# A change to a kernel

A Trainium2 kernel in Tile. Each change is traced through the code before it is run; then its result is given, and at the end why.

## The inputs

From the reference program:

~~~python
D_MODEL = 1024
BATCH = 1
SEQ = 512
DEPTH = 1
PLE_DIM = 256
D_FF = 4 * D_MODEL
EPS = 1e-6
RET_HEADS = 4
RET_DK = 128
RET_DV = 256
RET_CHUNK = 128
RET_QK = RET_HEADS * RET_DK
RET_V = RET_HEADS * RET_DV
ATT_PATTERNS = ((128, 1), (512, 4), (2048, 16))
N_GROUPS = len(ATT_PATTERNS)
ATT_HEADS = 4
ATT_HD = 128
ATT_W = ATT_HEADS * ATT_HD
ROPE_THETA = 10000.0
N_BRANCH = 2
IN_SIZES = (RET_QK, RET_QK, RET_V, RET_V,
            N_GROUPS * ATT_W, N_GROUPS * ATT_W, N_GROUPS * ATT_W,
            N_BRANCH * D_MODEL)
D_IN = int(sum(IN_SIZES))
IN_OFFSETS = tuple(int(o) for o in np.cumsum(IN_SIZES)[:-1])
kernel_name = "hybrid_gated_retention_dilated_attn_block"
_drawn_inputs = setup_inputs
def setup_inputs(seed: int = 0) -> dict:
    key = jax.random.key(seed)
    ks = jax.random.split(key, 20)
    f32 = jnp.float32
    def nrm(k, shape, scale):
        return jax.random.normal(k, shape, f32) * scale
    def gain(k, shape):
        return 1.0 + 0.02 * jax.random.normal(k, shape, f32)
    return {
        "x": nrm(ks[0], (BATCH, SEQ, D_MODEL), 1.0),
        "p": nrm(ks[1], (DEPTH, BATCH, SEQ, PLE_DIM), 1.0),
        "w_in": nrm(ks[2], (DEPTH, D_MODEL, D_IN), D_MODEL ** -0.5),
        "b_gate": nrm(ks[3], (DEPTH, N_BRANCH * D_MODEL), 0.01),
        "g_mix": gain(ks[4], (DEPTH, D_MODEL)),
        "q_gain": gain(ks[5], (DEPTH, N_GROUPS, ATT_HD)),
        "k_gain": gain(ks[6], (DEPTH, N_GROUPS, ATT_HD)),
        "ret_gn": gain(ks[7], (DEPTH, RET_V)),
        "w_ret_out": nrm(ks[8], (DEPTH, RET_V, D_MODEL), RET_V ** -0.5),
        "w_att_out": nrm(ks[9], (DEPTH, ATT_W, D_MODEL), ATT_W ** -0.5),
        "w_o": nrm(ks[10], (DEPTH, D_MODEL, D_MODEL), D_MODEL ** -0.5),
        "g_mlp": gain(ks[11], (DEPTH, D_MODEL)),
        "w_up": nrm(ks[12], (DEPTH, D_MODEL, D_FF), D_MODEL ** -0.5),
        "w_down": nrm(ks[13], (DEPTH, D_FF, D_MODEL), D_FF ** -0.5),
        "g_ple": gain(ks[14], (DEPTH, D_MODEL)),
        "w_ple_proj": nrm(ks[15], (DEPTH, PLE_DIM, D_MODEL), PLE_DIM ** -0.5),
        "w_ple_gate": nrm(ks[16], (DEPTH, D_MODEL, D_MODEL), D_MODEL ** -0.5),
    }
def setup_inputs(seed=0):
    import zlib
    import numpy as np
    out = dict(_drawn_inputs(seed))
    spreads = {}
    factors = {'b_gate': 28.29,
     'g_mix': 4.202,
     'q_gain': 39.781,
     'k_gain': 39.525,
     'ret_gn': 21.755,
     'g_mlp': 12.223,
     'g_ple': 200.0,
     'p': 8.0,
     'w_ple_proj': 8.0,
     'w_ple_gate': 8.0}
    for name, (base, spread) in spreads.items():
        noise = np.random.default_rng([zlib.crc32(name.encode()), seed]).standard_normal(out[name].shape)
        drawn = base * np.exp(spread * noise) if base else spread * noise
        out[name] = __import__('jax').numpy.asarray(drawn.astype(out[name].dtype))
    for name, factor in factors.items():
        out[name] = (out[name] * factor).astype(out[name].dtype)
    return out
~~~

## The kernel

This version passes the check below.

~~~python
from contextlib import ExitStack
import numpy as np
import concourse.bacc as bacc
import concourse.bass as bass
import concourse.tile as tile
from concourse import mybir
from concourse.bass_utils import run_bass_kernel_spmd
from concourse.masks import make_identity
F32 = mybir.dt.float32
F32R = mybir.dt.float32r
AF = mybir.ActivationFunctionType
ALU = mybir.AluOpType
AX = mybir.AxisListType
P = 128
S = 512
D = 1024
NT = S // P
KD = D // P
DFF = 4 * D
NF = DFF // 512
H = 4
HD = 128
NG = 3
DIL = 4
EPS = 1e-6
SCALE = HD ** -0.5
NEG = -3.0e38
WARM = 12
RQ, RK, RV, RG = 0, 512, 1024, 2048
AQ, AK, AV = 3072, 4608, 6144
GR, GA = 7680, 8704
def shape_constants():
    f = np.float32
    pos = np.arange(S, dtype=f)
    lin = np.arange(64, dtype=f) * f(1 / 63)
    ret = (1 / (10000.0 ** lin.astype(np.float64)).astype(f)).astype(f)
    rope = np.power(10000.0, (-np.arange(0, HD, 2, dtype=f) / f(HD)).astype(np.float64)).astype(f)
    cst = np.zeros((2, S, 2, HD), f)
    for n, fr in enumerate((rope, ret)):
        ang = (pos[:, None] * fr[None]).astype(np.float64)
        c, s = np.cos(ang).astype(f), np.sin(ang).astype(f)
        cst[n, :, 0] = np.concatenate([c, c], 1)
        cst[n, :, 1] = np.concatenate([-s, s], 1)
    i, j = np.arange(P)[:, None], np.arange(P)[None]
    mask = np.full((P, 4 * P), NEG, f)
    mask[:, 0:P][j >= i] = 0.0
    mask[:, P : 2 * P][j <= i] = 0.0
    mask[:, 2 * P : 3 * P][j <= i] = 0.0
    mask[:, 3 * P :][(j <= i) & ((i - j) % 4 == 0)] = 0.0
    log_g = np.log1p(-np.exp2(-5.0 - np.arange(H, dtype=np.float64)))
    d = np.arange(S)[None] - np.arange(P)[:, None]
    dec = np.exp(log_g[:, None, None] * np.maximum(d, 0)[None]) * (HD ** -0.5)
    dec = np.where(d[None] >= 0, dec, 0.0).astype(f)
    return {"c_rot": cst.reshape(2 * S, 2 * HD), "c_mask": mask, "c_dec": dec}
def R(ap):
    return ap.bitcast(F32R)
class Block:
    def __init__(self, ctx, tc, a):
        self.tc, self.nc, self.a = tc, tc.nc, a
        pool = lambda n, b, **k: ctx.enter_context(tc.tile_pool(name=n, bufs=b, **k))
        self.const = pool("const", 1)
        self.wraw = pool("wraw", 3)
        self.wsp = pool("wsp", 4)
        self.bigp = pool("bigp", 16)
        self.tmpp = pool("tmpp", 12)
        self.tabp = pool("tabp", 4)
        self.sm = pool("sm", 8)
        self.psg = pool("psg", 4, space=bass.MemoryType.PSUM)
        self.psa = pool("psa", 4, space=bass.MemoryType.PSUM)
        self.dram = pool("dram", 1, space=bass.MemoryType.DRAM)
        self.n = 0
        self.ev = 0
        self.clock = 0
        self.queue = []
        self.done = set()
        self.plan, self.raws, self.loaded, self.used = [], [], [], 0
    def later(self, lag, fn, key=None):
        self.queue.append((self.clock + lag, fn, key))
    def pop(self, i):
        _, fn, key = self.queue.pop(i)
        fn()
        if key is not None:
            self.done.add(key)
    def tick(self):
        self.clock += 1
        for i, (ready, _, _) in enumerate(self.queue):
            if ready <= self.clock:
                self.pop(i)
                return
    def force(self, key):
        while key not in self.done:
            self.pop(0)
    def nm(self, s):
        self.n += 1
        return f"{s}{self.n}"
    def big(self, s="b"):
        return self.bigp.tile([P, 4, 512], F32, tag="big", name=self.nm(s))
    def tmp(self, s="t"):
        return self.tmpp.tile([P, 512], F32, tag="tmp", name=self.nm(s))
    def small(self, w, s="s"):
        return self.sm.tile([P, w], F32, tag=f"sm{w}", name=self.nm(s))
    def bank(self, s="pa"):
        return self.psa.tile([P, 512], F32, tag="psa", name=self.nm(s))
    def gbank(self, s="pg"):
        return self.psg.tile([P, 512], F32, tag="psg", name=self.nm(s))
    def evac(self, out, in_):
        self.ev ^= 1
        if self.ev:
            self.nc.scalar.activation(out, in_, AF.Copy)
        else:
            self.nc.vector.tensor_copy(out, in_)
    AHEAD = 2
    def plan_rows(self, w, c0, nk, r0=0):
        for u in range(nk // 2):
            self.plan.append((w[r0 + 256 * u : r0 + 256 * (u + 1), c0 : c0 + 512], 2 * u if w is self.w_in else None))
    def plan_cols(self, w, c0, nk):
        for u in range(nk // 4):
            self.plan.append((w[512 * u : 512 * (u + 1), c0 : c0 + 256], 4 * u if w is self.w_in else None))
    def fetch(self, n):
        while len(self.raws) < min(len(self.plan), n):
            src, g0 = self.plan[len(self.raws)]
            raw = self.wraw.tile([P, 1024], F32, tag="raw", name=self.nm("raw"))
            k = src.shape[0] // P
            raw = raw.rearrange("p (k n) -> p k n", k=k)
            self.nc.sync.dma_start(raw, src.rearrange("(k p) n -> p k n", p=P))
            self.raws.append((raw, g0))
    def ahead(self, n):
        while len(self.loaded) < min(len(self.plan), self.used + n):
            self.fetch(len(self.loaded) + 1)
            self.loaded.append(self.split_unit(*self.raws[len(self.loaded)]))
    def units(self, n):
        self.ahead(n + (self.AHEAD if self.used else 0))
        out = self.loaded[self.used : self.used + n]
        self.used += n
        return out
    def split_unit(self, raw, g0):
        nc = self.nc
        k = raw.shape[1]
        hi = self.wsp.tile([P, 1024], F32, tag="whi", name=self.nm("whi")).rearrange("p (k n) -> p k n", k=k)
        lo = self.wsp.tile([P, 1024], F32, tag="wlo", name=self.nm("wlo")).rearrange("p (k n) -> p k n", k=k)
        if g0 is None:
            nc.scalar.activation(R(hi), raw, AF.Copy)
            nc.vector.tensor_tensor(R(lo), raw, hi, op=ALU.subtract)
        else:
            for i in range(k):
                g = self.gcol[:, g0 + i : g0 + i + 1]
                nc.scalar.activation(R(hi[:, i]), raw[:, i], AF.Copy, scale=g)
                nc.vector.scalar_tensor_tensor(R(lo[:, i]), raw[:, i], g, hi[:, i], op0=ALU.mult, op1=ALU.subtract)
        return R(hi), R(lo)
    def mm3(self, ps, sh, sl, mh, ml, first, last):
        t = self.nc.tensor
        t.matmul(ps, sh, mh, start=first, stop=False)
        t.matmul(ps, sh, ml, start=False, stop=False)
        t.matmul(ps, sl, mh, start=False, stop=last)
    def rows_gemm(self, act, nk, consume, perm=False, group=2, need=None, wave=None):
        banks = [None] * NT
        nu = nk // 2
        if wave is not None:
            us = []
            def part(t, u):
                if u == 0:
                    banks[t] = self.gbank()
                wh, wl = us[u]
                for k in range(2):
                    kk = 2 * u + k
                    sh, sl = self.stat(act, kk, t, perm)
                    self.mm3(banks[t], sh, sl, wh[:, k], wl[:, k], kk == 0, kk == nk - 1)
                if u == nu - 1:
                    consume(t, banks[t])
            for m in range(NT):
                with ExitStack() as st:
                    pass
                    wave(m)
                    us += self.units(1)
                    if m < NT - 1:
                        for t in range(m):
                            part(t, m)
                    self.force(("h", m, 1))
                    if m < NT - 1:
                        for u in range(m + 1):
                            part(m, u)
            for t in range(NT - 1):
                part(t, NT - 1)
            for u in range(nu):
                part(NT - 1, u)
            return
        for u0 in range(0, nu, group):
            us = self.units(min(group, nu - u0))
            for t in range(NT):
                if need is not None:
                    need(t)
                if u0 == 0:
                    banks[t] = self.gbank()
                for u, (wh, wl) in enumerate(us):
                    for k in range(2):
                        kk = 2 * (u0 + u) + k
                        sh, sl = self.stat(act, kk, t, perm)
                        self.mm3(banks[t], sh, sl, wh[:, k], wl[:, k], kk == 0, kk == nk - 1)
                    if u0 + u < nu - 1:
                        self.tick()
                if u0 + len(us) == nu:
                    consume(t, banks[t])
                    self.tick()
    def stat(self, act, k, t, perm):
        out = []
        for part in act:
            c = part[k // 4][:, k % 4]
            out.append(R(c.rearrange("p (l r) -> p r l", r=DIL)[:, t] if perm else c[:, t * P : (t + 1) * P]))
        return out
    def cols_gemm(self, act, nk, consume):
        banks = [self.gbank(), self.gbank()]
        nu = nk // 4
        us = self.units(nu)
        for n in range(2):
            for u, (wh, wl) in enumerate(us):
                for k in range(4):
                    kk = 4 * u + k
                    c = slice(n * P, (n + 1) * P)
                    self.mm3(banks[n], wh[:, k, c], wl[:, k, c],
                             R(act[0][kk // 4][:, kk % 4]), R(act[1][kk // 4][:, kk % 4]),
                             kk == 0, kk == nk - 1)
                    if kk == nk - 1:
                        consume(n, banks[n])
                    if k % 2:
                        self.tick()
    def rstd(self, ss, w, count):
        v, r = self.small(w, "v"), self.small(w, "r")
        self.nc.vector.tensor_scalar(v, ss, 1.0 / count, EPS, op0=ALU.mult, op1=ALU.add)
        self.nc.gpsimd.tensor_tensor(r, v, self.mhalf[:, :w], op=ALU.pow)
        return r
    def split_T(self, src, t, gcol, c, dst):
        nc = self.nc
        for part in src:
            n = part.shape[1] // P
            ps = self.bank("pt")
            for k in range(n):
                nc.tensor.transpose(ps[:, k * P : (k + 1) * P], part[:, k * P : (k + 1) * P], self.ident)
            for k in range(n):
                if gcol is None:
                    break
                i, o = ps[:, k * P : (k + 1) * P], slice(t * P, (t + 1) * P)
                kk = c + k
                g = gcol(kk)
                hi, lo = dst[0][kk // 4][:, kk % 4, o], dst[1][kk // 4][:, kk % 4, o]
                nc.scalar.activation(R(hi), i, AF.Copy, scale=g)
                nc.vector.scalar_tensor_tensor(R(lo), i, g, hi, op0=ALU.mult, op1=ALU.subtract)
            if gcol is None:
                pv = ps.rearrange("p (k t) -> p k t", k=4)
                hi, lo = (d[c // 4][:, :, t * P : (t + 1) * P] for d in dst)
                nc.scalar.activation(R(hi), pv, AF.Copy)
                nc.vector.tensor_tensor(R(lo), pv, hi, op=ALU.subtract)
            c += n
    def norm_T(self, x, t, goff, dst, key, lag):
        nc = self.nc
        ss = self.small(2, "ss")
        for h in range(2):
            j = self.tmp("j")
            nc.scalar.activation(j, x[:, h * 512 : (h + 1) * 512], AF.Square, accum_out=ss[:, h : h + 1])
        s1 = self.small(1, "s1")
        nc.vector.tensor_tensor(s1, ss[:, 0:1], ss[:, 1:2], op=ALU.add)
        r = self.rstd(s1, 1, D)
        for h in range(2):
            y = self.tmp("y")
            nc.vector.tensor_scalar(y, x[:, h * 512 : (h + 1) * 512], r, None, op0=ALU.mult)
            gain = None if goff is None else lambda k: self.gcol[:, goff + k : goff + k + 1]
            self.later(lag, lambda y=y, h=h: self.split_T([y], t, gain, 4 * h, dst), (key, t, h))
    def new_act(self, nbig, s):
        return ([self.big(s + "h") for _ in range(nbig)], [self.big(s + "l") for _ in range(nbig)])
    def setup(self):
        nc, a = self.nc, self.a
        rows = self.const.tile([48, P], F32, name="rows")
        names = ("g_mix", "ret_gn", "g_mlp", "g_ple", "b_gate")
        def row_loads(ns):
            for n in ns:
                o, k = 8 * names.index(n), a[n].shape[1] // P
                nc.sync.dma_start(rows[o : o + k], a[n][0].rearrange("(k p) -> k p", p=P))
        row_loads(names[:1])
        self.x_tiles = []
        xb = [self.big("x") for _ in range(2)]
        for t in range(NT):
            v = xb[t // 2].rearrange("p (t c) n -> p t (c n)", t=2)[:, t % 2]
            for h in range(2):
                c = slice(h * 512, (h + 1) * 512)
                nc.sync.dma_start(v[:, c], a["x"][0, t * P : (t + 1) * P, c])
            self.fetch(min(t + 1, 3))
            self.x_tiles.append(v)
        self.ident = self.const.tile([P, P], F32, name="ident")
        make_identity(nc, self.ident)
        warm = self.tmp("warm")
        nc.vector.memset(warm, 0.0)
        wb, wps = warm.bitcast(mybir.dt.bfloat16), self.bank("warm")
        for _ in range(WARM):
            nc.tensor.matmul(wps, wb[:, :P], wb[:, :512], start=True, stop=True)
        self.mhalf = self.const.tile([P, H], F32, name="mhalf")
        nc.gpsimd.memset(self.mhalf, -0.5)
        self.gcol = self.const.tile([P, 48], F32, name="gcol")
        def turn(lo, hi):
            ps = self.bank()
            nc.tensor.transpose(ps[:, lo:hi], rows[lo:hi], self.ident[lo:hi, lo:hi])
            nc.vector.tensor_copy(self.gcol[:, lo:hi], ps[:, lo:hi])
        turn(0, 8)
        row_loads(names[1:])
        self.turn_rows = lambda: turn(0, 48)
        self.rot_c = self.big("rotc")
        rc = self.rot_c.rearrange("p (s u) (v e) -> p s (u v) e", s=2, v=2)
        for s in range(2):
            nc.sync.dma_start(rc[:, s], a["c_rot"][s * S : (s + 1) * S].rearrange("(t p) e -> p t e", p=P))
        self.rc = rc
        mg = self.big("mg")
        self.mask = mg[:, 0]
        nc.sync.dma_start(self.mask, a["c_mask"])
        gv = mg.rearrange("p a b -> p (a b)")[:, 512:].rearrange("p (n w) -> p n w", n=4)
        for n, name in enumerate(("q_gain", "k_gain")):
            g = a[name][0]
            nc.sync.dma_start(gv[:, 2 * n], bass.AP(tensor=g.tensor, offset=g.offset, ap=[[0, P], [1, NG * HD]]))
            for half in range(2):
                nc.sync.dma_start(
                    gv[:, 2 * n + 1].rearrange("p (g e) -> p g e", g=NG)[:, :, half * 64 : half * 64 + 64],
                    bass.AP(tensor=g.tensor, offset=g.offset + 64 * (1 - half), ap=[[0, P], [HD, NG], [1, 64]]))
        self.gains = gv
    def rotate(self, zn, C, Sn):
        nc = self.nc
        t1, t2, o = self.tmp("ro"), self.tmp("ro"), self.tmp("ro")
        v4 = lambda ap: ap.rearrange("p (h e) -> p h e", h=H)
        bc = lambda ap, w: ap.unsqueeze(1).to_broadcast([P, H, w])
        nc.gpsimd.tensor_tensor(v4(t1), v4(zn), bc(C, HD), op=ALU.mult)
        for half in range(2):
            o0, i0 = half * 64, 64 - half * 64
            nc.vector.tensor_tensor(v4(t2)[:, :, o0 : o0 + 64], v4(zn)[:, :, i0 : i0 + 64],
                                    bc(Sn[:, o0 : o0 + 64], 64), op=ALU.mult)
        nc.vector.tensor_tensor(o, t1, t2, op=ALU.add)
        return o
    def heads_T(self, rots, perm, lag):
        out = self.big("hT")
        def head(h):
            ps = self.bank("ph")
            for t in range(NT):
                self.nc.tensor.transpose(ps[:, t * P : (t + 1) * P], rots[t][:, h * HD : (h + 1) * HD], self.ident)
            if perm:
                self.evac(out[:, h].rearrange("p (r l) -> p r l", r=DIL), ps.rearrange("p (l r) -> p r l", r=DIL))
            else:
                self.evac(out[:, h], ps)
        for h in range(H):
            self.later(lag, lambda h=h: head(h))
        return out
    def tables(self, g, n):
        C = self.tabp.tile([P, NT, HD], F32, tag="tab", name=self.nm("C"))
        Sn = self.tabp.tile([P, NT, HD], F32, tag="tab", name=self.nm("S"))
        for o, part, gi in ((C, 0, 2 * n), (Sn, 1, 2 * n + 1)):
            self.nc.gpsimd.tensor_tensor(
                o, self.rc[:, 0, :, part * HD : (part + 1) * HD],
                self.gains[:, gi, g * HD : (g + 1) * HD].unsqueeze(1).to_broadcast([P, NT, HD]), op=ALU.mult)
        return C, Sn
    def att_proj(self, g, n, **kw):
        nc = self.nc
        C, Sn = self.tables(g, n)
        rots = []
        def consume(t, ps):
            ss = self.small(H, "ss")
            j = self.tmp("j")
            for h in range(H):
                c = slice(h * HD, (h + 1) * HD)
                nc.scalar.activation(j[:, c], ps[:, c], AF.Square, accum_out=ss[:, h : h + 1])
            r = self.rstd(ss, H, HD)
            zn = self.tmp("zn")
            nc.vector.tensor_tensor(zn.rearrange("p (h e) -> p h e", h=H), ps.rearrange("p (h e) -> p h e", h=H),
                                    r.unsqueeze(2).to_broadcast([P, H, HD]), op=ALU.mult)
            rots.append(self.rotate(zn, C[:, t], Sn[:, t]))
        self.rows_gemm(self.hT, KD, consume, **kw)
        return self.heads_T(rots, g > 0, 8)
    def v_proj(self, perm):
        v = self.big("v")
        self.rows_gemm(self.hT, KD, lambda t, ps: self.evac(v[:, t], ps), perm=perm)
        return v
    def softmax(self, sc, w, nh, mask, m, l):
        nc = self.nc
        s, e = self.tmp("sm"), self.tmp("se")
        sv = s[:, : nh * w].rearrange("p (h e) -> p h e", h=nh)
        nc.vector.tensor_tensor(sv, sc[:, : nh * w].rearrange("p (h e) -> p h e", h=nh),
                                mask.unsqueeze(1).to_broadcast([P, nh, w]), op=ALU.add)
        nc.vector.tensor_reduce(m, sv, axis=AX.X, op=ALU.max)
        nb = self.small(nh, "nb")
        nc.vector.tensor_scalar(nb, m, -SCALE, None, op0=ALU.mult)
        for h in range(nh):
            c = slice(h * w, (h + 1) * w)
            nc.scalar.activation(e[:, c], s[:, c], AF.Exp, bias=nb[:, h : h + 1], scale=SCALE,
                                 accum_out=l[:, h : h + 1])
        return e
    def transpose4(self, e):
        ps = self.bank("pe")
        for k in range(4):
            self.nc.tensor.transpose(ps[:, k * P : (k + 1) * P], e[:, k * P : (k + 1) * P], self.ident)
        pT = self.tmp("pT")
        self.evac(pT, ps)
        return pT
    def attention(self, g, **kw):
        nc = self.nc
        qT = self.att_proj(g, 0, **kw)
        if g == 0:
            self.later(4, self.turn_rows)
        kT = self.att_proj(g, 1)
        v = self.v_proj(g > 0)
        oT = self.big("oT")
        st = self.const.tile([P, NT, 2, H], F32, name=f"st{g}")
        def scores(r):
            m, l = st[:, r, 0], st[:, r, 1]
            rs = slice(r * P, (r + 1) * P)
            es, pTs = [], []
            wide = g == 0 and r > 0
            if not wide:
                sc = self.bank("sc")
                for h in range(H):
                    nc.tensor.matmul(sc[:, h * P : (h + 1) * P], qT[:, h, rs], kT[:, h, rs], start=True, stop=True)
                es.append(self.softmax(sc, P, H, self.mask[:, 128 * (g + 1) : 128 * (g + 2)], m, l))
            else:
                for hp in range(2):
                    sc = self.bank("sc")
                    for h in range(2):
                        nc.tensor.matmul(sc[:, h * 256 : (h + 1) * 256], qT[:, 2 * hp + h, rs],
                                         kT[:, 2 * hp + h, (r - 1) * P : (r + 1) * P], start=True, stop=True)
                    hs = slice(2 * hp, 2 * hp + 2)
                    es.append(self.softmax(sc, 256, 2, self.mask[:, 0:256], m[:, hs], l[:, hs]))
            for e in es:
                self.later(6, lambda e=e: pTs.append(self.transpose4(e)))
            self.later(10, lambda: values(r, wide, pTs), ("att", g, r))
        def values(r, wide, pTs):
            po = self.bank("po")
            for h in range(H):
                if wide:
                    blocks = [(r - 1 + b, pTs[h // 2][:, (2 * (h % 2) + b) * P : (2 * (h % 2) + b + 1) * P])
                              for b in range(2)]
                else:
                    blocks = [(r, pTs[0][:, h * P : (h + 1) * P])]
                for b, (vt, pt) in enumerate(blocks):
                    nc.tensor.matmul(po[:, h * P : (h + 1) * P], v[:, vt, h * HD : (h + 1) * HD], pt,
                                     start=b == 0, stop=b == len(blocks) - 1)
            pv = po.rearrange("p (h i) -> p h i", h=H)
            if g > 0:
                self.evac(oT[:, :, r * P : (r + 1) * P], pv)
            else:
                ov = oT.rearrange("p h (q a l) -> p h q a l", q=DIL, a=NT)
                self.evac(ov[:, :, :, r], pv.rearrange("p h (l q) -> p h q l", q=DIL))
        for r in range(NT):
            self.later(2, lambda r=r: scores(r))
        return oT, st
    def to_strided(self, st):
        nc = self.nc
        d = self.dram.tile([S, 2 * H], F32, name="st_dram")
        nc.sync.dma_start(d.rearrange("(a u) c -> u a c", u=P), st.rearrange("p a k h -> p a (k h)"))
        out = self.const.tile([P, NT, 2, H], F32, name="st0p")
        nc.sync.dma_start(out.rearrange("p r k h -> p (r k h)"), d.rearrange("(l r) c -> l (r c)", r=DIL))
        return out
    def merge(self, groups, oh, ol):
        nc = self.nc
        groups[0] = (groups[0][0], self.to_strided(groups[0][1]))
        t3 = lambda s: self.sm.tile([P, NT, H], F32, tag="sm16", name=self.nm(s))
        M, den = t3("M"), None
        ms = [st[:, :, 0] for _, st in groups]
        ls = [st[:, :, 1] for _, st in groups]
        nc.vector.tensor_tensor(M, ms[0], ms[1], op=ALU.max)
        M2 = t3("M")
        nc.vector.tensor_tensor(M2, M, ms[2], op=ALU.max)
        es = []
        for g in range(NG):
            d, e, w = t3("d"), t3("e"), t3("w")
            nc.vector.tensor_tensor(d, ms[g], M2, op=ALU.subtract)
            nc.scalar.activation(e, d, AF.Exp, scale=SCALE)
            nc.vector.tensor_tensor(w, e, ls[g], op=ALU.mult)
            es.append(e)
            if den is None:
                den = w
            else:
                n = t3("n")
                nc.vector.tensor_tensor(n, den, w, op=ALU.add)
                den = n
        inv = t3("inv")
        nc.vector.reciprocal(inv, den)
        cs = []
        for g in range(NG):
            c = t3("c")
            nc.vector.tensor_tensor(c, es[g], inv, op=ALU.mult)
            cs.append(c)
        accs = [None] * H
        nat = lambda ap: ap.rearrange("p (l r) -> p r l", r=DIL)
        def weigh(h, g):
            self.force(("att", g, NT - 1))
            ps = self.bank("pc")
            for r in range(DIL):
                nc.tensor.transpose(ps[:, r * P : (r + 1) * P],
                                    cs[g][:, r, h : h + 1].to_broadcast([P, P]), self.ident)
            t = self.tmp("mt")
            nc.vector.tensor_tensor(t, groups[g][0][:, h], ps, op=ALU.mult)
            if g == 0:
                accs[h] = t
                return
            n = self.tmp("mt")
            nc.gpsimd.tensor_tensor(n, accs[h], t, op=ALU.add)
            accs[h] = n
            if g == NG - 1:
                av = n.rearrange("p (r l) -> p r l", r=DIL)
                nc.scalar.activation(R(nat(oh[:, h])), av, AF.Copy)
                nc.vector.tensor_tensor(R(nat(ol[:, h])), av, nat(oh[:, h]), op=ALU.subtract)
        for h in range(H):
            for g in range(NG):
                self.later(8, lambda h=h, g=g: weigh(h, g), ("O", h, g))
    def ret_proj(self):
        rots = []
        def consume(t, ps):
            z = self.tmp("rz")
            self.nc.scalar.activation(z, ps, AF.Copy)
            rots.append(self.rotate(z, self.rc[:, 1, t, :HD], self.rc[:, 1, t, HD:]))
        self.rows_gemm(self.hT, KD, consume)
        return self.heads_T(rots, False, 7)
    def retention(self):
        nc = self.nc
        dec = self.big("dec")
        nc.sync.dma_start(dec, self.a["c_dec"].rearrange("h p c -> p h c"))
        qT = self.ret_proj()
        kT = self.ret_proj()
        A = ([], [])
        for pr in range(2):
            v = self.v_proj(False)
            G = self.big("G")
            def consume(t, ps):
                s = self.tmp("sg")
                nc.scalar.activation(s, ps, AF.Sigmoid)
                nc.vector.tensor_tensor(G[:, t], s, ps, op=ALU.mult)
            self.rows_gemm(self.hT, KD, consume)
            for part in A:
                part.append(self.big("A"))
            for hh in range(2):
                self.ret_head(2 * pr + hh, qT, kT, v, G, dec, A)
        return A
    def ret_head(self, h, qT, kT, v, G, dec, A):
        nc = self.nc
        c = slice((h % 2) * 256, (h % 2) * 256 + 256)
        sT = []
        def scores(j):
            w = S - j * P
            sc = self.bank("rs")
            nc.tensor.matmul(sc[:, :w], kT[:, h, j * P : (j + 1) * P], qT[:, h, j * P :], start=True, stop=True)
            t = self.tmp("rsT")
            nc.vector.tensor_tensor(t[:, :w], sc[:, :w], dec[:, h, :w], op=ALU.mult)
            sT.append(t)
        def values(i):
            y = self.bank("ry")[:, :256]
            ss = self.small(1, "ss")
            for j in range(i + 1):
                nc.tensor.matmul(y, sT[j][:, (i - j) * P : (i - j + 1) * P], v[:, j, c], start=j == 0, stop=j == i)
            At = self.tmp("At")
            nc.scalar.activation(At[:, 256:], y, AF.Square, accum_out=ss)
            r = self.rstd(ss, 1, 256)
            nc.vector.scalar_tensor_tensor(At[:, :256], y, r, G[:, i, c], op0=ALU.mult, op1=ALU.mult)
            self.later(3, lambda: self.split_T([At[:, :256]], i, lambda k: self.gcol[:, 8 + k : 9 + k], 2 * h, A),
                       ("A", h, i))
        for j in range(NT):
            self.later(0, lambda j=j: scores(j))
        for i in range(NT):
            self.later(2, lambda i=i: values(i))
    def mix(self, A, O):
        nc = self.nc
        mx = self.new_act(2, "m")
        for c in range(0, 4, 2):
            parts = {}
            for br, act, nk, bo in (("a", O, H, 40), ("r", A, KD, 32)):
                for cc in (c, c + 1):
                    sg = []
                    def gate(n, ps):
                        s = self.tmp("gs")
                        b = bo + 2 * cc + n
                        nc.scalar.activation(s, ps, AF.Sigmoid, bias=self.gcol[:, b : b + 1])
                        sg.append(s)
                    def branch(n, ps):
                        t = self.tmp("gt")
                        nc.vector.tensor_tensor(t, sg[n], ps, op=ALU.mult)
                        kk = 2 * cc + n
                        if br == "a":
                            parts[kk] = t
                            return
                        m = self.tmp("gm")
                        nc.gpsimd.tensor_tensor(m, t, parts[kk], op=ALU.add)
                        hi, lo = mx[0][kk // 4][:, kk % 4], mx[1][kk // 4][:, kk % 4]
                        nc.scalar.activation(R(hi), m, AF.Copy)
                        nc.vector.tensor_tensor(R(lo), m, hi, op=ALU.subtract)
                    self.cols_gemm(self.hT, KD, gate)
                    for h in range(H):
                        if br == "a":
                            self.force(("O", h, NG - 1))
                        else:
                            for i in range(NT):
                                self.force(("A", h, i))
                    self.cols_gemm(act, nk, branch)
        return mx
    def plan_mix(self):
        for c in range(0, 4, 2):
            for gate, w, nk in ((GA, self.a["w_att_out"][0], H), (GR, self.a["w_ret_out"][0], KD)):
                for cc in (c, c + 1):
                    self.plan_cols(self.w_in, gate + 256 * cc, KD)
                    self.plan_cols(w, 256 * cc, nk)
    def tail(self, mx):
        nc, a = self.nc, self.a
        xb = [self.big("x1") for _ in range(2)]
        xs = [xb[t // 2].rearrange("p (t c) n -> p t (c n)", t=2)[:, t % 2] for t in range(NT)]
        for t in range(NT):
            nc.sync.dma_start(xs[t], a["x"][0, t * P : (t + 1) * P])
        def add(half):
            def f(t, ps):
                v = xs[t][:, half * 512 : (half + 1) * 512]
                nc.vector.tensor_tensor(v, v, ps, op=ALU.add)
            return f
        pT = self.big("pT")
        for t in range(NT):
            pt = self.tmp("p")
            nc.sync.dma_start(pt[:, :256], a["p"][0, 0, t * P : (t + 1) * P])
            def turn(t=t, pt=pt):
                ps = self.bank("pp")
                for k in range(2):
                    nc.tensor.transpose(ps[:, k * P : (k + 1) * P], pt[:, k * P : (k + 1) * P], self.ident)
                hi, lo = pT[:, 0:2, t * P : (t + 1) * P], pT[:, 2:4, t * P : (t + 1) * P]
                pv = ps[:, :256].rearrange("p (k t) -> p k t", k=2)
                nc.scalar.activation(R(hi), pv, AF.Copy)
                nc.vector.tensor_tensor(R(lo), pv, hi, op=ALU.subtract)
            self.later(4, turn, ("p", t))
        self.rows_gemm(mx, KD, add(0))
        h2 = self.new_act(2, "h2")
        def last(t, ps):
            add(1)(t, ps)
            self.norm_T(xs[t], t, 16, h2, "h2", 4)
        self.rows_gemm(mx, KD, last)
        pp = [self.big("pp") for _ in range(2)]
        for half in range(2):
            self.rows_gemm(([pT[:, 0:2]], [pT[:, 2:4]]), 2, lambda t, ps: self.evac(pp[half][:, t], ps),
                           need=lambda t: self.force(("p", t)))
        for t in range(NT):
            for h in range(2):
                self.force(("h2", t, h))
        h3 = None
        us = {}
        for f in range(NF + 1):
            if f < NF:
                u = self.new_act(1, "u")
                us[f] = u
                for c in range(2):
                    def act(n, ps):
                        r, q = self.tmp("ur"), self.tmp("uq")
                        nc.scalar.activation(r, ps, AF.Relu)
                        nc.gpsimd.tensor_tensor(q, r, r, op=ALU.mult)
                        hi, lo = u[0][0][:, 2 * c + n], u[1][0][:, 2 * c + n]
                        nc.scalar.activation(R(hi), q, AF.Copy)
                        nc.vector.tensor_tensor(R(lo), q, hi, op=ALU.subtract)
                    self.cols_gemm(h2, KD, act)
            if f > 0:
                ub = us.pop(f - 1)
                for half in range(2):
                    cons = add(half)
                    if f == NF and half == 1:
                        h3 = self.new_act(2, "h3")
                        def cons(t, ps):
                            add(1)(t, ps)
                            self.norm_T(xs[t], t, 24, h3, "h3", 3)
                    self.rows_gemm(ub, 4, cons)
        out = self.a["out"][0]
        for half in range(2):
            def fin(t, ps):
                for q in range(2):
                    i = slice(q * 256, (q + 1) * 256)
                    c = slice(half * 512 + q * 256, half * 512 + (q + 1) * 256)
                    s, o = self.tmp("fs"), self.tmp("fo")
                    nc.scalar.activation(s[:, i], ps[:, i], AF.Sigmoid)
                    nc.vector.tensor_tensor(o[:, i], s[:, i], pp[half][:, t, i], op=ALU.mult)
                    nc.vector.tensor_tensor(s[:, i], o[:, i], xs[t][:, c], op=ALU.add)
                    nc.sync.dma_start(out[t * P : (t + 1) * P, c], s[:, i])
            self.rows_gemm(h3, KD, fin, need=lambda t: self.force(("h3", t, 1)), group=(4, 2)[half])
    def make_plan(self):
        a, w = self.a, self.w_in
        for g in range(NG):
            for c in (AQ, AK, AV):
                self.plan_rows(w, c + 512 * g, KD)
        for c in (RQ, RK, RV, RG, RV + 512, RG + 512):
            self.plan_rows(w, c, KD)
        self.plan_mix()
        for half in range(2):
            self.plan_rows(a["w_o"][0], 512 * half, KD)
        for half in range(2):
            self.plan_rows(a["w_ple_proj"][0], 512 * half, 2)
        for f in range(NF + 1):
            if f < NF:
                for c in range(2):
                    self.plan_cols(a["w_up"][0], 512 * f + 256 * c, KD)
            if f > 0:
                for half in range(2):
                    self.plan_rows(a["w_down"][0], 512 * half, 4, 512 * (f - 1))
        for half in range(2):
            self.plan_rows(a["w_ple_gate"][0], 512 * half, KD)
    def run(self):
        self.w_in = self.a["w_in"][0]
        self.make_plan()
        self.setup()
        self.hT = self.new_act(2, "h")
        norm = lambda t: self.norm_T(self.x_tiles[t], t, None, self.hT, "h", 0)
        groups = [self.attention(g, **({"wave": norm} if g == 0 else {})) for g in range(NG)]
        oh, ol = self.big("oh"), self.big("ol")
        self.later(12, lambda: self.merge(groups, oh, ol))
        A = self.retention()
        mx = self.mix(A, ([oh], [ol]))
        self.tail(mx)
        assert self.used == len(self.plan) and not self.queue
_INS = ["x", "p", "w_in", "b_gate", "g_mix", "q_gain", "k_gain", "ret_gn", "w_ret_out", "w_att_out", "w_o",
        "g_mlp", "w_up", "w_down", "g_ple", "w_ple_proj", "w_ple_gate"]
def kernel(**inputs):
    nc = bacc.Bacc("TRN2", target_bir_lowering=False, num_devices=1)
    data = {n: np.ascontiguousarray(inputs[n]) for n in _INS}
    data.update(shape_constants())
    arrays, aps = {}, {}
    for n, v in data.items():
        arrays[f"in_{n}"] = v
        aps[n] = nc.dram_tensor(f"in_{n}", v.shape, mybir.dt.from_np(v.dtype), kind="ExternalInput").ap()
    aps["out"] = nc.dram_tensor("out_0", (1, S, D), F32, kind="ExternalOutput").ap()
    with tile.TileContext(nc) as tc:
        with ExitStack() as ctx:
            Block(ctx, tc, aps).run()
    r = run_bass_kernel_spmd(nc, [arrays], core_ids=[0])
    return r.results[0]["out_0"]
~~~

## The check

Each version is built for the chip and then run in the instruction-level simulator with its race detector on. The run must end, and the outputs must be finite and agree with the reference within bounds. A version can fail by a data race, a semaphore race, a deadlock, NaN or inf, wrong values, a read of memory that it has not written, or a refusal by the build. The simulator fills memory that was never written with NaN and refuses most reads of bytes that still belong to an earlier tile. Tile gives a tile its slot at its first write; tiles of one tag take their slots in the order in which the code first writes them, while other ready work may be reordered; a deadlock over slots is found when the kernel is built.

## Change 1, to the kernel above

~~~diff
--- before.py
+++ after.py
@@ -73,6 +73,7 @@
         self.clock = 0
         self.queue = []
         self.done = set()
+        self.pinned = False
         self.plan, self.raws, self.loaded, self.used = [], [], [], 0
     def later(self, lag, fn, key=None):
         self.queue.append((self.clock + lag, fn, key))
@@ -129,7 +130,7 @@
             self.fetch(len(self.loaded) + 1)
             self.loaded.append(self.split_unit(*self.raws[len(self.loaded)]))
     def units(self, n):
-        self.ahead(n + (self.AHEAD if self.used else 0))
+        self.ahead(n + (0 if self.pinned else self.AHEAD))
         out = self.loaded[self.used : self.used + n]
         self.used += n
         return out
@@ -144,7 +145,7 @@
         else:
             for i in range(k):
                 g = self.gcol[:, g0 + i : g0 + i + 1]
-                nc.scalar.activation(R(hi[:, i]), raw[:, i], AF.Copy, scale=g)
+                self.pin(nc.scalar.activation(R(hi[:, i]), raw[:, i], AF.Copy, scale=g))
                 nc.vector.scalar_tensor_tensor(R(lo[:, i]), raw[:, i], g, hi[:, i], op0=ALU.mult, op1=ALU.subtract)
         return R(hi), R(lo)
     def mm3(self, ps, sh, sl, mh, ml, first, last):
@@ -168,17 +169,17 @@
                 if u == nu - 1:
                     consume(t, banks[t])
             for m in range(NT):
-                with ExitStack() as st:
-                    pass
-                    wave(m)
-                    us += self.units(1)
-                    if m < NT - 1:
-                        for t in range(m):
-                            part(t, m)
-                    self.force(("h", m, 1))
-                    if m < NT - 1:
-                        for u in range(m + 1):
-                            part(m, u)
+                self.pinned = True
+                wave(m)
+                us += self.units(1)
+                if m < NT - 1:
+                    for t in range(m):
+                        part(t, m)
+                self.force(("h", m, 1))
+                if m < NT - 1:
+                    for u in range(m + 1):
+                        part(m, u)
+                self.pinned = False
             for t in range(NT - 1):
                 part(t, NT - 1)
             for u in range(nu):
@@ -223,6 +224,9 @@
                         consume(n, banks[n])
                     if k % 2:
                         self.tick()
+    def pin(self, ins):
+        if self.pinned:
+            self.tc.keep_in_program_order(ins)
     def rstd(self, ss, w, count):
         v, r = self.small(w, "v"), self.small(w, "r")
         self.nc.vector.tensor_scalar(v, ss, 1.0 / count, EPS, op0=ALU.mult, op1=ALU.add)
@@ -247,7 +251,7 @@
             if gcol is None:
                 pv = ps.rearrange("p (k t) -> p k t", k=4)
                 hi, lo = (d[c // 4][:, :, t * P : (t + 1) * P] for d in dst)
-                nc.scalar.activation(R(hi), pv, AF.Copy)
+                self.pin(nc.scalar.activation(R(hi), pv, AF.Copy))
                 nc.vector.tensor_tensor(R(lo), pv, hi, op=ALU.subtract)
             c += n
     def norm_T(self, x, t, goff, dst, key, lag):
@@ -255,7 +259,7 @@
         ss = self.small(2, "ss")
         for h in range(2):
             j = self.tmp("j")
-            nc.scalar.activation(j, x[:, h * 512 : (h + 1) * 512], AF.Square, accum_out=ss[:, h : h + 1])
+            self.pin(nc.scalar.activation(j, x[:, h * 512 : (h + 1) * 512], AF.Square, accum_out=ss[:, h : h + 1]))
         s1 = self.small(1, "s1")
         nc.vector.tensor_tensor(s1, ss[:, 0:1], ss[:, 1:2], op=ALU.add)
         r = self.rstd(s1, 1, D)
~~~

### Trace

1. The diff, in order.
   - `__init__` adds the Python flag `self.pinned = False`.
   - `units` changes its lookahead from "2 if used else 0" to "0 if pinned else 2". It touches tags raw, whi and wlo.
   - `split_unit` wraps the gain-scaled ScalarE copy into `hi[:, i]` in `self.pin(...)`.
   - `rows_gemm` drops an empty `ExitStack` and sets the flag around each wave trip. It touches the order of loads and matmuls.
   - `pin` is new and calls `self.tc.keep_in_program_order(ins)` when the flag is set.
   - `split_T` wraps the ScalarE evacuation of a psa bank into hT.
   - `norm_T` wraps the Square with `accum_out`.

2. The removed `with ExitStack() as st: pass` entered no context, so no priority, dependency or wait leaves with it. The body keeps its order: `wave(m)`, `units(1)`, earlier parts, `force`, own parts. No operand or access pattern is altered anywhere.

3. Where is the flag true? It is set at the start of each trip m and cleared at its end. `self.pinned` is assigned before `setup()` runs, so no attribute is missing. Only the first `rows_gemm` of group 0 receives `wave`. `consume` runs in `part` when `u == nu - 1`, which is 3. Inside the loop the own parts reach at most u = 2 and the earlier parts use u = m ≤ 2. Every `consume`, with its Squares and rotations, therefore runs with the flag false.

4. Unit counts, by hand. nk = 8, so nu = 4.
   - m=0: used 0, `ahead(1)` loads unit 0.
   - m=1: used 1, `ahead(1)` loads unit 1.
   - m=2: unit 2.
   - m=3: unit 3, leaving used = 4 and loaded = 4.

   The old code at m=2 traced unit 4 and at m=3 unit 5. `us[u]` reads us[0] through us[3], and each `us += self.units(1)` appends one entry before use. At m=1, `part(0, 1)` reads us[1], already appended. At the end `part(t, 3)` reads us[3], appended at m=3. No index is missing.

5. Can a pinned split wait on a slot whose release lies later in program order? Tags whi and wlo have `bufs` 4, and the wave keeps units 0 to 3 alive until `part(NT - 1, u)` after the loop. A fifth split inside the pinned region would have needed unit 0's slot, whose last readers are traced after the loop. Later pinned evacuations feed those readers, and that would be a cycle. With lookahead 0, exactly four splits are pinned, for slots 0 to 3. The line `0 if self.pinned else self.AHEAD` closes this cycle.

6. Raw slots: 3. `setup` fetches raws 0, 1 and 2. At m=3 `fetch(4)` needs raw 0's slot, released after the m=0 split's `hi` and `lo`. Those precede everything pinned at m=3, and neither reads anything produced later. The DMA for raw 3 sits behind setup loads of rotation, mask and gains, all into fresh slots, so it has no edge to later work.

7. Pinned ScalarE sequence for one trip: Square, Square, two split copies (k = 2, one per `i`), evacuation of h=0, evacuation of h=1. Inputs at m=0: the Square needs x, the split needs raw 0 and gcol[:, 0:8], and the evacuation needs transposes of y. y needs `r`, which comes through VectorE and GpSimd from both Squares. Each input's producer comes earlier in program order. gcol's columns are written by `turn(0, 8)` in setup, on VectorE. At m=2 and m=3 the sequence repeats with the same backward-only edges.

8. Does a pool tag force a pinned first write behind something later? Tag tmp: warm, then j, j, y, y per trip makes 17 tiles over 12 slots. The thirteenth is the second y of m=2. It needs a release from warm or from m=0's j or y. The j tiles have no reader, and y's readers are trip-0 transposes, so all releases lie behind. Trip 3's j tiles likewise rely on trips 0 and 1.

9. PSUM, tag psa, 4 banks: warm, the `turn` bank, then two pt banks per trip. The third trip-local bank reuses warm's, released by the warm matmuls. The next one needs the `turn` bank, released by VectorE's copy into gcol, and later ones follow the evacuations of earlier pt banks by ScalarE and the `lo` subtraction on VectorE. The pt bank at m=1, h=0 is the fifth and needs just one earlier bank released. psg has 4 banks, one allocated at `part(t, 0)` for each t, so none is reused in the wave.

10. Other tags: sm1 takes s1, v and r per trip, 12 over 8 slots, each released by VectorE or GpSimd work of its own trip. bigp holds x (2), rotc, mg and hT (4), which is 8 of 16. tabp takes two tables of four. No tag makes a pinned write wait forward.

11. Are matmul flags and order intact? Bank 0 gets u=0 at m=0, u=1 at m=1, u=2 at m=2, and u=3 after the loop. Bank 3 gets u=0 to 3 after the loop. `first` is kk == 0 and `last` is kk == 7, so each bank opens once. Groups sit in separate psg tiles, and the Trainium skill's PSUM page limits the clearing by a first matmul to its own bank, so none erases another's bits.

12. After the wave: the k projection calls `units(2)` with the flag false, so `ahead(4)` loads units 4 to 7. Unit 4 takes unit 0's slot, whose readers are all traced already. The next call has used 6 and loads 8 and 9 over units 4 and 5, whose matmuls come first in the trace. This meets the old code's schedule at loaded = 8. The removed `if self.used` mattered only for used = 0, and that call is pinned.

13. Does dropping order elsewhere expose a race? Pinning adds edges and removes none. `lo` reads `hi` after the ScalarE write, still a tracked dependency, as is `turn_rows` rewriting gcol against earlier splits. `turn_rows` rewrites columns 0 to 7 with the same values.

14. Is `pin` legal? It receives the result of `nc.scalar.activation`, and outside the wave that result is ignored. The method `keep_in_program_order` is not defined in the printed lines. The Trainium skill does not say what it does, so the trace takes its name at its word. If it instead ordered the instruction against every ScalarE instruction, setup has no ScalarE compute ahead, and steps 5 to 10 hold equally.

15. Weighing: arithmetic is unchanged, and all new order follows a program order in which slots always suffice. The riskiest place is the pinned split at m=3, taking the fourth and last whi slot while units 0 to 2 stay live. The zero lookahead under `self.pinned` closes it. The remaining doubt is the builder method itself, or a slot deadlock found at build. The forecast is that the version passes.

Verdict before the run: it passes the check (chance of passing: 85 in 100).

### Result

The version passed the check.

## Why change 1 passed

A near version deadlocked:

~~~text
DeadlockException: Deadlock detected!
Tile C187_889 (needed by I-891, InstTensorTensor from kernel.py::354) is waiting for a slot of tag 'tab' of pool 'tabp' (bufs=4); all of that tag's slots are held by C109_486, C15_147, S110_487, S16_148.
Tile whi57_278 (needed by I-280, InstActivation from kernel.py::148) is waiting for a slot of tag 'whi' of pool 'wsp' (bufs=4); all of that tag's slots are held by whi25_166, whi38_208, whi40_214, whi43_222.
Tile raw114_498 (needed by I-499, InstDMACopy from kernel.py::126) is waiting for a slot of tag 'raw' of pool 'wraw' (bufs=3); all of that tag's slots are held by raw111_490, raw56_276, raw70_344.
[cut]
~~~

From that version to this one:

~~~diff
--- before.py
+++ after.py
@@ -131,5 +131,5 @@
             self.loaded.append(self.split_unit(*self.raws[len(self.loaded)]))
     def units(self, n):
-        self.ahead(n + (self.AHEAD if self.used else 0))
+        self.ahead(n + (0 if self.pinned else self.AHEAD))
         out = self.loaded[self.used : self.used + n]
         self.used += n
~~~

The weak place is the weight-slot supply during the wave. `wsp` has 4 buffers, and units 0 to 3 all stay live until the matmuls traced after the loop: `part(t, NT - 1)` and `part(NT - 1, u)`.

In the near version `units` asked for `n + 2` once `used` was nonzero. Trip 1 therefore traced splits 1, 2 and 3, and trip 2 traced split 4, pinned by `self.pin(nc.scalar.activation(R(hi[:, i]), ...))`. That is the message's `whi57_278`, with four holders: `whi25_166`, `whi38_208`, `whi40_214` and `whi43_222`.

It needed unit 0's slot, whose last reader, `part(3, 0)`, needs token block 3 of hT. The evacuation that writes that block, `self.pin(nc.scalar.activation(R(hi), pv, AF.Copy))`, is pinned later in program order, behind the split. That closes the cycle. The `raw` and `tab` waits are likely consequences.

Now `self.ahead(n + (0 if self.pinned else self.AHEAD))` traces one split per trip, four in all for four slots. Split 4 is first traced at the next projection's `units(2)`, after the flag is cleared and after every reader of unit 0. The deciding rule comes from the code's slot count and from the message: a pinned first write must not wait for a slot released only by work behind it.

On a chip. No chip run of this version is shown, and a pass in the simulator leaves that open.

The trace in hindsight. The forecast was right. Step 5 decided it: four live units, four slots, and a fifth pinned split would form a cycle. Step 4 recounts correctly: the older lookahead reaches unit 4 at trip 2 and unit 5 at trip 3, and the near version's held slots agree. Step 12's units 4 to 7 after the wave also recount. Step 14 took `keep_in_program_order` by its name, since its definition is not printed. The pass shows that the builder accepts the call, and the near deadlock fits an ordering of pinned instructions. Its exact scope stays unsettled.

To carry over. When instructions that take pool slots are held in program order, count, tag by tag, the first writes traced inside the held region, prefetches included, against the `bufs` of that tag, and check that each needed slot's last use does not depend on a held instruction that comes later.
